# Selection of which v-projection unit pairs in the chunk-gMLP layer use the seven-product block multiplication, with the weight loads and deferred activations that follow from it

A Trainium2 kernel in Tile, reviewed for correctness before it was run.

## The reference

~~~python
import jax, jax.numpy as jnp
from jax import lax
import numpy as np
D_MODEL = 1024
BATCH = 1
SEQ = 512
DEPTH = 2
DEC_BATCH = 8
DEC_SEQ = 1
PAST_LEN = 4096
PAGE_SIZE = 128
EXPAND = 2
D_A = D_MODEL
D_B = D_MODEL
D_AB = D_A + D_B
CONV_A_WIDTH = 31
CONV_B_WIDTH = 3
D_C = EXPAND * D_MODEL
N_C_HEADS = 8
C_HEAD_DIM = D_C // N_C_HEADS
CHUNK = 128
N_EVEN = (DEPTH + 1) // 2
N_ODD = DEPTH // 2
AB_SPLITS = (D_A, 2 * D_A, 2 * D_A + D_B, 2 * D_A + 2 * D_B, 2 * D_A + 3 * D_B)
AB_IN = 2 * D_A + 3 * D_B + D_AB
C_IN = 3 * D_C
DEEPNORM_ALPHA = (2 * DEPTH) ** 0.25
DEEPNORM_BETA = (8 * DEPTH) ** -0.25
LN_EPS = 1e-5
kernel_name = "hybrid_conformer_shortconv_chunkgmlp_decode_step"
def layer_norm(x, g, b):
    xf = x.astype(jnp.float32)
    mu = jnp.mean(xf, axis=-1, keepdims=True)
    var = jnp.mean(jnp.square(xf - mu), axis=-1, keepdims=True)
    y = (xf - mu) * lax.rsqrt(var + LN_EPS) * g.astype(jnp.float32) + b.astype(jnp.float32)
    return y.astype(x.dtype)
def causal_dwconv(x, buf, w, bias):
    width = w.shape[0]
    xp = jnp.concatenate([buf.astype(x.dtype), x], axis=1)
    y = lax.conv_general_dilated(
        xp, w[:, None, :].astype(x.dtype), window_strides=(1,), padding='VALID',
        dimension_numbers=('NWC', 'WIO', 'NWC'), feature_group_count=x.shape[-1])
    if bias is not None:
        y = y + bias.astype(x.dtype)
    return y, xp[:, xp.shape[1] - (width - 1):]
def ab_mixer(x, buf_a, buf_b, w_in, conv_a_w, conv_a_b, norm_a_g, norm_a_b, conv_b_w, w_out):
    z = jnp.einsum('bld,de->ble', x, w_in)
    a_val, a_gate, b_post, c_pre, h, g = jnp.split(z, AB_SPLITS, axis=-1)
    a = a_val * jax.nn.sigmoid(a_gate)
    a, new_a = causal_dwconv(a, buf_a, conv_a_w, conv_a_b)
    a = jax.nn.silu(layer_norm(a, norm_a_g, norm_a_b))
    s, new_b = causal_dwconv(c_pre * h, buf_b, conv_b_w, None)
    bo = b_post * s
    y = jnp.concatenate([a, bo], axis=-1) * jax.nn.silu(g)
    return jnp.einsum('ble,ed->bld', y, w_out), new_a, new_b
def c_mixer(x, w_in, w_s, b_s, norm_v_g, norm_v_b, w_out):
    z = jnp.einsum('bld,de->ble', x, w_in)
    u, v, g = jnp.split(z, (D_C, 2 * D_C), axis=-1)
    u = jax.nn.gelu(u)
    v = layer_norm(jax.nn.gelu(v), norm_v_g, norm_v_b)
    bsz, seq = v.shape[0], v.shape[1]
    n_chunks = -(-seq // CHUNK)
    pad = n_chunks * CHUNK - seq
    vc = jnp.pad(v, ((0, 0), (0, pad), (0, 0))).reshape(bsz, n_chunks, CHUNK, N_C_HEADS, C_HEAD_DIM)
    w_causal = w_s * jnp.tril(jnp.ones((CHUNK, CHUNK), w_s.dtype))
    mix = jnp.einsum('hts,bnshd->bnthd', w_causal, vc) + jnp.transpose(b_s)[None, None, :, :, None]
    mix = mix.reshape(bsz, n_chunks * CHUNK, D_C)[:, :seq]
    y = u * mix * jax.nn.silu(g)
    return jnp.einsum('ble,ed->bld', y, w_out), v
def setup_inputs(seed: int = 0) -> dict:
    key = jax.random.key(seed)
    ks = jax.random.split(key, 20)
    f32 = jnp.float32
    nrm = lambda k, shape, s: jax.random.normal(k, shape, f32) * s
    return {
        "x_prompt": nrm(ks[0], (BATCH, SEQ, D_MODEL), 1.0),
        "x_sample": nrm(ks[1], (DEC_BATCH, DEC_SEQ, D_MODEL), 1.0),
        "cache_conv_a": nrm(ks[2], (N_EVEN, DEC_BATCH, CONV_A_WIDTH - 1, D_A), 0.5),
        "cache_conv_b": nrm(ks[3], (N_EVEN, DEC_BATCH, CONV_B_WIDTH - 1, D_B), 1.0),
        "w_in_ab": nrm(ks[4], (N_EVEN, D_MODEL, AB_IN), D_MODEL ** -0.5),
        "conv_a_w": nrm(ks[5], (N_EVEN, CONV_A_WIDTH, D_A), CONV_A_WIDTH ** -0.5),
        "conv_a_b": nrm(ks[6], (N_EVEN, D_A), 0.02),
        "norm_a_g": 1.0 + nrm(ks[7], (N_EVEN, D_A), 0.05),
        "norm_a_b": nrm(ks[8], (N_EVEN, D_A), 0.02),
        "conv_b_w": nrm(ks[9], (N_EVEN, CONV_B_WIDTH, D_B), CONV_B_WIDTH ** -0.5),
        "w_out_ab": nrm(ks[10], (N_EVEN, D_AB, D_MODEL), DEEPNORM_BETA * D_AB ** -0.5),
        "w_in_c": nrm(ks[11], (N_ODD, D_MODEL, C_IN), D_MODEL ** -0.5),
        "w_s_c": nrm(ks[12], (N_ODD, N_C_HEADS, CHUNK, CHUNK), CHUNK ** -0.5),
        "b_s_c": 1.0 + nrm(ks[13], (N_ODD, N_C_HEADS, CHUNK), 0.1),
        "norm_v_g": 1.0 + nrm(ks[14], (N_ODD, D_C), 0.05),
        "norm_v_b": nrm(ks[15], (N_ODD, D_C), 0.02),
        "w_out_c": nrm(ks[16], (N_ODD, D_C, D_MODEL), DEEPNORM_BETA * D_C ** -0.5),
        "ln_g": 1.0 + nrm(ks[17], (DEPTH, D_MODEL), 0.05),
        "ln_b": nrm(ks[18], (DEPTH, D_MODEL), 0.02),
    }
def reference(x_prompt, x_sample, cache_conv_a, cache_conv_b, w_in_ab, conv_a_w, conv_a_b,
              norm_a_g, norm_a_b, conv_b_w, w_out_ab, w_in_c, w_s_c, b_s_c, norm_v_g, norm_v_b,
              w_out_c, ln_g, ln_b):
    xp, xs = x_prompt, x_sample
    bp = x_prompt.shape[0]
    conv_a_p, conv_a_s, conv_b_p, conv_b_s, v_c_s = [], [], [], [], []
    for l in range(DEPTH):
        if l % 2 == 0:
            e = l // 2
            params = (w_in_ab[e], conv_a_w[e], conv_a_b[e], norm_a_g[e], norm_a_b[e], conv_b_w[e], w_out_ab[e])
            zero_a = jnp.zeros((bp, CONV_A_WIDTH - 1, D_A), xp.dtype)
            zero_b = jnp.zeros((bp, CONV_B_WIDTH - 1, D_B), xp.dtype)
            out_p, na_p, nb_p = ab_mixer(xp, zero_a, zero_b, *params)
            out_s, na_s, nb_s = ab_mixer(xs, cache_conv_a[e], cache_conv_b[e], *params)
            conv_a_p.append(na_p); conv_b_p.append(nb_p)
            conv_a_s.append(na_s); conv_b_s.append(nb_s)
        else:
            o = l // 2
            params = (w_in_c[o], w_s_c[o], b_s_c[o], norm_v_g[o], norm_v_b[o], w_out_c[o])
            out_p, _ = c_mixer(xp, *params)
            out_s, v_s = c_mixer(xs, *params)
            v_c_s.append(v_s)
        xp = layer_norm(DEEPNORM_ALPHA * xp + out_p, ln_g[l], ln_b[l])
        xs = layer_norm(DEEPNORM_ALPHA * xs + out_s, ln_g[l], ln_b[l])
    return (xp, xs, jnp.stack(conv_a_p), jnp.stack(conv_a_s), jnp.stack(conv_b_p),
            jnp.stack(conv_b_s), jnp.stack(v_c_s))
_drawn_inputs = setup_inputs
def setup_inputs(seed=0):
    import zlib
    import numpy as np
    out = dict(_drawn_inputs(seed))
    spreads = {}
    factors = {'conv_a_b': 8.0, 'norm_a_g': 8.0, 'norm_a_b': 31.193, 'b_s_c': 3.692, 'norm_v_b': 2.752}
    for name, (base, spread) in spreads.items():
        noise = np.random.default_rng([zlib.crc32(name.encode()), seed]).standard_normal(out[name].shape)
        drawn = base * np.exp(spread * noise) if base else spread * noise
        out[name] = __import__('jax').numpy.asarray(drawn.astype(out[name].dtype))
    for name, factor in factors.items():
        out[name] = (out[name] * factor).astype(out[name].dtype)
    return out
~~~

## The kernel before

This version read memory that it had not written, or went out of bounds:

~~~text
RuntimeError: Attempt to read data for sbuf tensor mv_6434 (id: 571) accessed memory that's uninitialized
~~~

~~~python
import math
from contextlib import ExitStack
import concourse.bass as bass
import concourse.tile as tile
from concourse import mybir
from concourse._compat import with_exitstack
from concourse.masks import make_identity
F32 = mybir.dt.float32
F32R = mybir.dt.float32r
BF16 = mybir.dt.bfloat16
AF = mybir.ActivationFunctionType
ALU = mybir.AluOpType
AX = mybir.AxisListType
P = 128
D = 1024
E2 = 2048
SEQ = 512
NS = 8
T = SEQ + NS
TH = T // 2
KT = 8
WA = 31
WB = 3
PADA = WA - 1
PADB = WB - 1
NH = 8
NC = 4
ALPHA = 4.0 ** 0.25
EPS = 1e-5
PA_W = 0
PA_B = 31
PA_G = 32
PA_BB = 33
PB_W = 34
LN0_G, LN0_B, LN1_G, LN1_B = 37, 38, 39, 40
NPA = 41
WSLOTS = 12
NRAW = 4
AHEAD = 10
VPAIRS = (10, 13)
FORMS_AT = (4, 5, 6, 7)
V_FINISH = 2
def _plan(text):
    return [(t[0], *map(int, t[1:])) for t in text.split()]
PLAN = (
    _plan("u01 u2 g01 g2 u34 u5 g34 g5 u67 g6 g7"),
    _plan("u01 u2 g01 g2 u34 u5 g34 g5 u67 g6 g7"),
)
CUT = 260
NWARM = 28
DVE_BIAS = (5, 7)
@with_exitstack
def decoder_kernel(
    ctx: ExitStack,
    tc: tile.TileContext,
    xT: bass.AP,
    w0: bass.AP,
    wu: bass.AP,
    cache_a: bass.AP,
    cache_b: bass.AP,
    pa_in: bass.AP,
    pv_in: bass.AP,
    wsT_in: bass.AP,
    bs_in: bass.AP,
    ws00_in: bass.AP,
    y_out: bass.AP,
    cap_out: bass.AP,
    cas_out: bass.AP,
    cbp_out: bass.AP,
    cbs_out: bass.AP,
    vs_out: bass.AP,
):
    nc = tc.nc
    const = ctx.enter_context(tc.tile_pool(name="const", bufs=1))
    slots = ctx.enter_context(tc.tile_pool(name="slots", bufs=1))
    wpool = ctx.enter_context(tc.tile_pool(name="wpool", bufs=1))
    tpool = ctx.enter_context(tc.tile_pool(name="tpool", bufs=1))
    tiny = ctx.enter_context(tc.tile_pool(name="tiny", bufs=1))
    cps = ctx.enter_context(tc.tile_pool(name="cps", bufs=2, space=bass.MemoryType.PSUM))
    zps = ctx.enter_context(tc.tile_pool(name="zps", bufs=2, space=bass.MemoryType.PSUM))
    mps = ctx.enter_context(tc.tile_pool(name="mps", bufs=2, space=bass.MemoryType.PSUM))
    spill = ctx.enter_context(tc.tile_pool(name="spill", bufs=1, space=bass.MemoryType.DRAM))
    def xs_slot(dt, name):
        return slots.tile([P, T], dt, tag="X", name=name, bufs=16)
    def y_slot(dt, name, n=T):
        return slots.tile([P, n], dt, tag="Y", name=name, bufs=17)
    def r_slot(name, dt=F32, shape=(P, T)):
        return slots.tile(list(shape), dt, tag="R", name=name, bufs=16)
    def tmp(name):
        return tpool.tile([P, T], F32, tag="T", name=name, bufs=7)
    def btmp(name):
        return tpool.tile([P, T], F32, tag="B", name=name, bufs=4)
    def zt(name):
        return zps.tile([P, 2, 512], F32, tag="z", name=name)
    def mt(name):
        return mps.tile([P, 512], F32, tag="m", name=name)
    def zh(z):
        return z[:, :, :TH]
    def two(t):
        return t.rearrange("p (a b) -> p a b", a=2)
    def hs(h):
        return slice(h * TH, (h + 1) * TH)
    def w_slot(name, shape=(P, KT, P), tag="W"):
        return wpool.tile(list(shape), F32R, tag=tag, name=name, bufs={"W": WSLOTS, "M": 3, "raw": NRAW}[tag])
    def load_raw(n):
        raw = wpool.tile([P, KT, P], F32, tag="raw", name=f"raw_{n}", bufs=NRAW)
        nc.sync.dma_start(raw, wu[n - 2])
        return raw
    class Chain:
        def __init__(self):
            self.last = None
        def add(self, make):
            if self.last is None:
                self.last = make().ins
            else:
                with tc.issue_after(self.last):
                    ins = make().ins
                self.last = ins
    casts = Chain()
    def high(out, src, n):
        if n >= 72 + min(VPAIRS, default=16):
            casts.add(lambda: nc.scalar.copy(out, src))
        else:
            nc.scalar.copy(out, src)
    def parts(n, raw, tags=("W", "W"), kind="w"):
        hi = w_slot(f"{kind}hi_{n}", tag=tags[0])
        high(hi, raw, n)
        lo = w_slot(f"{kind}lo_{n}", tag=tags[1])
        if n in BY_DMA and kind == "w":
            nc.scalar.mul(lo, raw, -1.0)
            nc.gpsimd.dma_start(lo, wu[n - 2], accum_op=ALU.add)
        else:
            nc.vector.tensor_tensor(lo, raw, hi.bitcast(F32), op=ALU.subtract)
        return hi, lo
    def load_unit(n):
        return parts(n, load_raw(n), EXTRA.get(n, ("W", "W")))
    def load_pair(n1, n2):
        r1, r2 = load_raw(n1), load_raw(n2)
        w = {}
        def part(key, src, n):
            t = w_slot(f"w{key}_{n1}", (P, 2, 4, P))
            high(t[:, 0], src, n)
            nc.vector.tensor_tensor(t[:, 1], src, t[:, 0].bitcast(F32), op=ALU.subtract)
            w[key] = lambda k: (t[:, 0, k], t[:, 1, k])
        part("a11", r1[:, :4], n1)
        nc.vector.tensor_tensor(r2[:, :4], r2[:, :4], r2[:, 4:], op=ALU.add)
        part("s1", r2[:, :4], n2)
        part("a12", r1[:, 4:], n1)
        nc.vector.tensor_tensor(r1[:, :4], r1[:, :4], r2[:, :4], op=ALU.add)
        part("s2", r1[:, :4], n1)
        part("a22", r2[:, 4:], n2)
        nc.vector.tensor_tensor(r2[:, 4:], r1[:, :4], r2[:, 4:], op=ALU.subtract)
        part("s3", r2[:, 4:], n2)
        nc.vector.tensor_tensor(r1[:, 4:], r1[:, 4:], r1[:, :4], op=ALU.add)
        part("s4", r1[:, 4:], n1)
        return w
    BY_DMA = set(range(10, 50)) | set(range(72, 78))
    EXTRA = {}
    for base in (64, 128):
        EXTRA[base + 6] = ("M", "M")
        EXTRA[base + 7] = ("M", "raw")
    JOBS = [(n,) for n in range(2, 72)]
    v = 0
    while v < 16:
        JOBS += [(72 + v, 73 + v)] if v in VPAIRS else [(72 + v,)]
        v += 2 if v in VPAIRS else 1
    def c_unit(half, tag, i):
        return 88 + 24 * half + 8 * (i // 4) + (0 if tag == "u" else 4) + i % 4
    for half in range(2):
        JOBS += [tuple(c_unit(half, tag, i) for i in ii) for tag, *ii in PLAN[half]]
        JOBS += [(88 + 24 * half + n,) for n in range(16, 24)]
    place = {job: j for j, job in enumerate(JOBS)}
    loaded = []
    def need(*job):
        j = place[job]
        ahead = lambda: sum(2 if len(q) == 1 else 7 for q in JOBS[j + 1 : len(loaded)])
        while len(loaded) < len(JOBS) and (len(loaded) <= j or ahead() < AHEAD):
            q = JOBS[len(loaded)]
            loaded.append(load_unit(*q) if len(q) == 1 else load_pair(*q))
        return loaded[j]
    def unit(n):
        return need(n)
    def mm(ps, w, ah, al, c):
        hi, lo = w
        for k in range(KT):
            for j, (a, b) in enumerate(((hi, ah), (lo, ah), (hi, al))):
                nc.tensor.matmul(
                    ps,
                    a[:, k, :],
                    b[k][:, c],
                    start=(k == 0 and j == 0),
                    stop=(k == KT - 1 and j == 2),
                )
    def halves(z):
        return [z[:, h, :] for h in range(2)]
    def mm2(z, w, ah, al, ks=range(KT)):
        hi, lo = w
        for k in ks:
            for h in range(2):
                for j, (a, b) in enumerate(((hi, ah), (lo, ah), (hi, al))):
                    nc.tensor.matmul(
                        z[h][:, :TH],
                        a[:, k, :],
                        b[k][:, hs(h)],
                        start=(k == 0 and j == 0),
                        stop=(k == KT - 1 and j == 2),
                    )
    warm = const.tile([P, P], BF16, name="warm")
    nc.vector.memset(warm, 1.0)
    wps = mt("warm")
    for j in range(NWARM):
        nc.tensor.matmul(wps[:, :P], warm, warm, start=True, stop=True)
    xh, xl = [], []
    w0h, w0l = [], []
    zg = zt("z_first")
    z0 = [[zg[:, j, :] for j in range(2)]]
    z0.append([cps.tile([P, SEQ], F32, tag="cv", name=f"z_first{j}") for j in range(2)])
    for k in range(KT):
        x = tmp(f"x_{k}")
        if k % 4 == 0:
            raw = wpool.tile([P, 4, 2, P], F32, tag="raw", name=f"raw_s{k}", bufs=NRAW)
            w0h.append(wpool.tile([P, 4, 2, P], F32R, tag="W", name=f"whi_s{k}", bufs=WSLOTS))
            w0l.append(wpool.tile([P, 4, 2, P], F32R, tag="W", name=f"wlo_s{k}", bufs=WSLOTS))
        q, j = k // 4, k % 4
        nc.sync.dma_start(raw[:, j], w0[:, k])
        cuts = 2 if k == 0 else 1
        for cut in range(cuts):
            c = slice(cut * T // cuts, (cut + 1) * T // cuts)
            nc.sync.dma_start(x[:, c], xT[:, k, c])
        h = xs_slot(F32R, f"xh_{k}")
        lo = xs_slot(F32R, f"xl_{k}")
        if k == 0:
            nc.vector.tensor_copy(w0h[q][:, j], raw[:, j])
        else:
            nc.scalar.copy(w0h[q][:, j], raw[:, j])
        nc.vector.tensor_tensor(w0l[q][:, j], raw[:, j], w0h[q][:, j].bitcast(F32), op=ALU.subtract)
        for cut in range(cuts):
            c = slice(cut * T // cuts, (cut + 1) * T // cuts)
            nc.scalar.copy(h[:, c], x[:, c])
            nc.vector.tensor_tensor(lo[:, c], x[:, c], h[:, c].bitcast(F32), op=ALU.subtract)
        xh.append(h)
        xl.append(lo)
        for m, (a, b) in enumerate(((w0h, xh), (w0l, xh), (w0h, xl))):
            for e in range(2):
                for hf in range(2):
                    nc.tensor.matmul(
                        z0[e][hf][:, :TH],
                        a[q][:, j, e, :],
                        b[k][:, hs(hf)],
                        start=(k == 0 and m == 0),
                        stop=(k == KT - 1 and m == 2),
                    )
    loaded.append(load_unit(2))
    pa = const.tile([P, KT, NPA], F32, name="pa")
    nc.sync.dma_start(pa, pa_in)
    ones_r = const.tile([P, P], F32R, name="ones_r")
    ones_d = ones_r.bitcast(F32)
    nc.gpsimd.memset(ones_d, 1.0 / D)
    ones_h = const.tile([P, P], F32, name="ones_h")
    nc.gpsimd.memset(ones_h, 2.0 / D)
    ident = const.tile([P, P], F32, name="ident")
    make_identity(nc, ident)
    eps = const.tile([P, 1], F32, name="eps")
    nc.gpsimd.memset(eps, EPS)
    neg_half = const.tile([P, NS], F32, name="neg_half")
    nc.gpsimd.memset(neg_half, -0.5)
    loaded.extend(load_unit(m) for m in range(3, 7))
    xs = []
    for j in range(2):
        t = wpool.tile([P, 4, NS, WA], F32, tag="M", name=f"xs_{j}", bufs=3)
        nc.sync.dma_start(t, cache_a[:, 4 * j : 4 * j + 4])
        xs.append(t)
    xb = tiny.tile([P, KT, NS, WB], F32, name="xb")
    nc.sync.dma_start(xb, cache_b)
    pv = const.tile([P, 2 * KT, 2], F32, name="pv")
    nc.sync.dma_start(pv, pv_in)
    ws00 = const.tile([P, NH], F32, name="ws00")
    nc.sync.dma_start(ws00, ws00_in)
    cA, sB = [], []
    apads, chs = [], []
    BG = 100000
    def one(j, name):
        if j % 2:
            return zt(name)[:, 0, :]
        return cps.tile([P, SEQ], F32, tag="cv", name=name)
    def soon():
        return tc.high_priority(3000)
    def background():
        return tc.high_priority(-BG)
    def conv_pair(pair):
        with background():
            acc = {}
            for i in pair:
                acc[i] = cps.tile([P, SEQ], F32, tag="cv", name=f"acc_{i}")
                nc.scalar.mul(acc[i], apads[i][:, 0:SEQ], pa[:, i, PA_W : PA_W + 1])
            for j in range(1, WA):
                for i in pair:
                    nc.vector.scalar_tensor_tensor(
                        acc[i],
                        apads[i][:, j : j + SEQ],
                        pa[:, i, PA_W + j : PA_W + j + 1],
                        acc[i],
                        op0=ALU.mult,
                        op1=ALU.add,
                    )
            for i in pair:
                nc.scalar.activation(
                    cA[i][:, :SEQ], acc[i], AF.Identity, bias=pa[:, i, PA_B : PA_B + 1]
                )
    n = 0
    for i in range(KT):
        if i == 0:
            z = zg
        else:
            z = zt(f"z_gate{i}")
            mm2(halves(z), unit(n), xh, xl)
        n += 1
        sg = tmp(f"sg_{i}")
        nc.scalar.activation(two(sg), zh(z), AF.Sigmoid)
        if i > 0:
            z = zt(f"z_val{i}")
            mm2(halves(z), unit(n), xh, xl)
        n += 1
        ap = y_slot(F32, f"apad_{i}", PADA + T)
        apads.append(ap)
        nc.gpsimd.memset(ap[:, :PADA], 0.0)
        if i == 0:
            for h in range(2):
                nc.vector.tensor_tensor(
                    ap[:, PADA + h * TH : PADA + (h + 1) * TH], z0[1][h][:, :TH], sg[:, hs(h)], op=ALU.mult
                )
        else:
            nc.vector.tensor_tensor(two(ap[:, PADA:]), zh(z), two(sg), op=ALU.mult)
        nc.gpsimd.tensor_copy(xs[i // 4][:, i % 4, :, PADA], ap[:, PADA + SEQ :])
        nc.gpsimd.dma_start(cap_out[:, i, :], ap[:, SEQ : SEQ + PADA])
        cA.append(r_slot(f"cA_{i}"))
        if i % 2 == 1:
            conv_pair((i - 1, i))
        z = zt(f"z_c{i}")
        mm2(halves(z), unit(n), xh, xl)
        n += 1
        c = tmp(f"c_{i}")
        nc.scalar.copy(two(c), zh(z))
        z = zt(f"z_h{i}")
        mm2(halves(z), unit(n), xh, xl)
        n += 1
        ch = y_slot(F32, f"ch_{i}", PADB + T)
        chs.append(ch)
        nc.gpsimd.memset(ch[:, :PADB], 0.0)
        nc.vector.tensor_tensor(two(ch[:, PADB:]), zh(z), two(c), op=ALU.mult)
        nc.gpsimd.tensor_copy(xb[:, i, :, PADB], ch[:, PADB + SEQ :])
        nc.gpsimd.dma_start(cbp_out[:, i, :], ch[:, SEQ : SEQ + PADB])
        s = r_slot(f"sB_{i}")
        sB.append(s)
        nc.scalar.mul(s[:, :SEQ], ch[:, 0:SEQ], pa[:, i, PB_W : PB_W + 1])
        for j in range(1, WB):
            nc.vector.scalar_tensor_tensor(
                s[:, :SEQ],
                ch[:, j : j + SEQ],
                pa[:, i, PB_W + j : PB_W + j + 1],
                s[:, :SEQ],
                op0=ALU.mult,
                op1=ALU.add,
            )
    nc.gpsimd.dma_start(cbs_out, xb)
    prodb = btmp("prodb")[:, : KT * NS * WB].rearrange("p (a b c) -> p a b c", a=KT, b=NS)
    nc.vector.tensor_tensor(
        prodb,
        xb,
        pa[:, :, None, PB_W : PB_W + WB].to_broadcast([P, KT, NS, WB]),
        op=ALU.mult,
    )
    sbs = tiny.tile([P, KT, NS], F32, name="sbs")
    nc.vector.tensor_reduce(sbs, prodb, axis=AX.X, op=ALU.add)
    for i in range(KT):
        nc.scalar.copy(sB[i][:, SEQ:], sbs[:, i, :])
    with background():
        for j in range(2):
            nc.gpsimd.dma_start(cas_out[:, 4 * j : 4 * j + 4], xs[j])
            proda = wpool.tile([P, 4, NS, WA], F32, tag="M", name=f"proda_{j}", bufs=3)
            nc.vector.tensor_tensor(
                proda,
                xs[j],
                pa[:, 4 * j : 4 * j + 4, None, PA_W : PA_W + WA].to_broadcast([P, 4, NS, WA]),
                op=ALU.mult,
            )
            cas = tiny.tile([P, 4, NS], F32, name=f"cas_{j}")
            nc.vector.tensor_reduce(cas, proda, axis=AX.X, op=ALU.add)
            for i in range(4 * j, 4 * j + 4):
                nc.scalar.activation(
                    cA[i][:, SEQ:], cas[:, i - 4 * j, :], AF.Identity, bias=pa[:, i, PA_B : PA_B + 1]
                )
    def mean_of(m, src, name):
        both = tpool.tile([P, T], F32R, tag="B", name=f"parts_{name}", bufs=4)
        nn = src.shape[-1]
        hi, lo = both[:, :nn], both[:, TH : TH + nn]
        nc.scalar.copy(hi, src)
        nc.vector.tensor_tensor(lo, src, hi.bitcast(F32), op=ALU.subtract)
        nc.tensor.matmul(m, ones_r, hi, start=True, stop=False)
        nc.tensor.matmul(m, ones_r, lo, start=False, stop=True)
    def col_stats(dst, src, func, bias=0.0):
        for h in range(2):
            m = mt("st")
            mean_of(m[:, :TH], src[:, hs(h)], f"col_{h}")
            nc.scalar.activation(dst[:, hs(h)], m[:, :TH], func, bias=bias)
    for i in range(KT):
        z = zt(f"z_post{i}")
        mm2(halves(z), unit(n), xh, xl)
        n += 1
        nc.vector.tensor_tensor(two(sB[i]), zh(z), two(sB[i]), op=ALU.mult)
    def split_y(i, g, other, tag, parts):
        h = y_slot(F32R, f"yh_{tag}{i}")
        lo = y_slot(F32R, f"yl_{tag}{i}")
        for j in range(parts):
            c = slice(j * T // parts, (j + 1) * T // parts)
            nc.vector.tensor_tensor(g[:, c], g[:, c], other[:, c], op=ALU.mult)
            nc.scalar.copy(h[:, c], g[:, c])
            nc.vector.tensor_tensor(lo[:, c], g[:, c], h[:, c].bitcast(F32), op=ALU.subtract)
        yh.append(h)
        yl.append(lo)
    def gated(br, tag):
        nonlocal n
        for i in range(KT):
            z = zt(f"z_g{tag}{i}")
            mm2(halves(z), unit(n), xh, xl)
            n += 1
            g = tmp(f"silu_{tag}{i}")
            if i == KT - 1:
                for h in range(2):
                    nc.scalar.activation(g[:, hs(h)], z[:, h, :TH], AF.Silu)
            else:
                nc.scalar.activation(two(g), zh(z), AF.Silu)
            split_y(i, g, br[i], tag, 2 if i == KT - 1 else 1)
    def norm_a():
        ssq = None
        tot = btmp("tot_a")
        nc.vector.tensor_tensor(tot, cA[0], cA[1], op=ALU.add)
        for i in range(2, KT):
            nc.vector.tensor_tensor(tot, tot, cA[i], op=ALU.add)
        mean = btmp("mean_a")
        col_stats(mean, tot, AF.Copy)
        for i in range(KT):
            nc.vector.tensor_tensor(cA[i], cA[i], mean, op=ALU.subtract)
            sq = btmp(f"sq_a{i}")
            nc.scalar.activation(sq, cA[i], AF.Square)
            if ssq is None:
                ssq = sq
            else:
                nc.vector.tensor_tensor(ssq, ssq, sq, op=ALU.add)
        rstd = btmp("rstd_a")
        col_stats(rstd, ssq, AF.Sqrt, bias=eps)
        nc.vector.reciprocal(rstd, rstd)
        for i in range(KT):
            nc.vector.tensor_tensor(cA[i], cA[i], rstd, op=ALU.mult)
            nc.scalar.activation(
                cA[i],
                cA[i],
                AF.Silu,
                scale=pa[:, i, PA_G : PA_G + 1],
                bias=pa[:, i, PA_BB : PA_BB + 1],
            )
    yh, yl = [], []
    gated(sB, "b")
    norm_a()
    res = []
    for d in range(KT):
        xr = tmp(f"xr_{d}")
        nc.sync.dma_start(xr, xT[:, d, :])
        r = r_slot(f"r_{d}")
        if d == 2:
            z = [cps.tile([P, SEQ], F32, tag="cv", name=f"z_o{d}{h}") for h in range(2)]
            mm2(z, unit(n), yh, yl)
            for h in range(2):
                nc.vector.scalar_tensor_tensor(
                    r[:, hs(h)], xr[:, hs(h)], ALPHA, z[h][:, :TH], op0=ALU.mult, op1=ALU.add
                )
        else:
            z = zt(f"z_o{d}")
            mm2(halves(z), unit(n), yh, yl)
            nc.vector.scalar_tensor_tensor(two(r), two(xr), ALPHA, zh(z), op0=ALU.mult, op1=ALU.add)
        n += 1
        res.append(r)
    yh, yl = [], []
    gated(cA, "a")
    def out_part(base, c0, c1, yh, yl, res, lnc, done, last=False, pool_sub=()):
        c = slice(c0, c1)
        nn = c1 - c0
        key = f"{base}_{c0}"
        tot = ssq = tot2 = None
        fold = KT - 1 if last else KT
        for d in range(KT):
            zb = one(d, f"z_p{key}_{d}")[:, :nn]
            mm(zb, unit(base + d), yh, yl, c)
            r = res[d][:, c]
            with soon():
                nc.vector.tensor_tensor(r, zb, r, op=ALU.add)
            if d == 1:
                tot = btmp(f"tot_{key}")[:, :nn]
                nc.vector.tensor_tensor(tot, res[0][:, c], r, op=ALU.add)
            elif d in (2, 3):
                nc.vector.tensor_tensor(tot, tot, r, op=ALU.add)
            if d < 3:
                continue
            if d == 3:
                sh = mt(f"shift_{key}")
                nc.tensor.matmul(sh[:, :nn], ones_h, tot, start=True, stop=True)
                for e in (4, 5, 0, 1, 2, 3, 6, 7):
                    nc.vector.tensor_tensor(res[e][:, c], res[e][:, c], sh[:, :nn], op=ALU.subtract)
            for e in range(4) if d == 3 else (d,):
                sq = tmp(f"sq_{key}_{e}")[:, :nn]
                nc.scalar.activation(sq, res[e][:, c], AF.Square)
                if e == 0:
                    ssq = sq
                elif e < fold:
                    nc.vector.tensor_tensor(ssq, ssq, sq, op=ALU.add)
            if d == 5:
                tot2 = btmp(f"tot2_{key}")[:, :nn]
                nc.vector.tensor_tensor(tot2, res[4][:, c], r, op=ALU.add)
            elif 5 < d < fold:
                nc.vector.tensor_tensor(tot2, tot2, r, op=ALU.add)
        def norm():
            m = mt(f"mean_{key}")
            q = mt(f"sqs_{key}")
            if last:
                nc.tensor.matmul(m[:, :nn], ones_d, tot2, start=True, stop=False)
                nc.tensor.matmul(m[:, :nn], ones_d, res[7][:, c], start=False, stop=True)
                nc.tensor.matmul(q[:, :nn], ones_d, ssq, start=True, stop=False)
                nc.tensor.matmul(q[:, :nn], ones_d, sq, start=False, stop=True)
            else:
                mean_of(m[:, :nn], tot2, f"tot_{key}")
                mean_of(q[:, :nn], ssq, f"ssq_{key}")
            msq = btmp(f"msq_{key}")[:, :nn]
            nc.scalar.activation(msq, m[:, :nn], AF.Square)
            if pool_sub:
                ms = btmp(f"ms_{key}")[:, :nn]
                nc.scalar.copy(ms, m[:, :nn])
            rstd = btmp(f"rstd_{key}")[:, :nn]
            with soon():
                nc.vector.tensor_tensor(rstd, q[:, :nn], msq, op=ALU.subtract)
                nc.scalar.activation(rstd, rstd, AF.Sqrt, bias=eps)
                nc.vector.reciprocal(rstd, rstd)
            for d in range(KT):
                r = res[d][:, c]
                if d in pool_sub:
                    nc.gpsimd.tensor_tensor(r, r, ms, op=ALU.subtract)
                else:
                    nc.vector.tensor_tensor(r, r, m[:, :nn], op=ALU.subtract)
            for d in range(KT):
                r = res[d][:, c]
                g = pa[:, d, lnc : lnc + 1]
                bias = pa[:, d, lnc + 1 : lnc + 2]
                if last:
                    if d % 4 == 0:
                        out = wpool.tile([P, 4, nn], F32, tag="raw", name=f"out_{d}", bufs=NRAW)
                    o = out[:, d % 4, :]
                    nc.vector.tensor_tensor(r, r, rstd, op=ALU.mult)
                    if d in DVE_BIAS:
                        nc.vector.tensor_scalar(o, r, g, bias, op0=ALU.mult, op1=ALU.add)
                    else:
                        nc.scalar.activation(o, r, AF.Identity, scale=g, bias=bias)
                    if d % 2 == 1:
                        e = d % 4
                        nc.sync.dma_start(y_out[:, d - 1 : d + 1, c], out[:, e - 1 : e + 1, :])
                    continue
                nc.vector.tensor_tensor(r, r, rstd, op=ALU.mult)
                nc.scalar.activation(r, r, AF.Identity, scale=g, bias=bias)
                done(d, c0, c1)
        return norm
    x1h = [None] * KT
    x1l = [None] * KT
    last_act = [None]
    def split_x1(d, c0, c1):
        c = slice(c0, c1)
        if c0 == 0:
            x1h[d] = xs_slot(F32R, f"x1h_{d}")
            x1l[d] = xs_slot(F32R, f"x1l_{d}")
        last_act[0] = nc.scalar.copy(x1h[d][:, c], res[d][:, c]).ins
        nc.vector.tensor_tensor(
            x1l[d][:, c], res[d][:, c], x1h[d][:, c].bitcast(F32), op=ALU.subtract
        )
    out_part(n, 0, TH, yh, yl, res, LN0_G, split_x1)()
    out_part(n, TH, T, yh, yl, res, LN0_G, split_x1)()
    n += KT
    NV = 2 * KT
    NVF = 6
    vt = [None] * NV
    vtok = [None] * NV
    vs = tiny.tile([P, NV, NS], F32, name="vs")
    stats = y_slot(F32, "stats", NC * NV * 6).rearrange("p (a b c) -> p a b c", a=NC, b=NV)
    def v_tok(i):
        nc.gpsimd.tensor_copy(vs[:, i, :], vt[i][:, SEQ:])
        m = mt(f"vt_{i}")
        for c in range(NC):
            nc.tensor.transpose(m[:, c * P : (c + 1) * P], vt[i][:, c * P : (c + 1) * P], ident)
        t = tmp(f"vtok_{i}")[:, :SEQ]
        nc.scalar.copy(t, m)
        for c in range(NC):
            nc.vector.bn_stats(stats[:, c, i, :], t[:, c * P : (c + 1) * P])
        vtok[i] = spill.tile([P, SEQ], F32, name=f"vd_{i}")
        nc.gpsimd.dma_start(vtok[i], t)
    xf = [[None] * 4 for _ in range(4)]
    def x_forms(k):
        b11, b12 = res[k][:, hs(0)], res[k][:, hs(1)]
        b21, b22 = res[k + 4][:, hs(0)], res[k + 4][:, hs(1)]
        full = [tmp(f"xf_{k}_{j}") for j in range(2)]
        f = [full[j // 2][:, hs(j % 2)] for j in range(4)]
        nc.vector.tensor_tensor(f[0], b11, b12, op=ALU.subtract)
        nc.vector.scalar_tensor_tensor(f[1], f[0], -1.0, b22, op0=ALU.mult, op1=ALU.subtract)
        nc.vector.tensor_tensor(f[2], b22, b12, op=ALU.subtract)
        nc.vector.scalar_tensor_tensor(f[3], f[1], -1.0, b21, op0=ALU.mult, op1=ALU.subtract)
        for j in range(4):
            t = r_slot(f"xf{j}_{k}", F32R, (P, 2, TH))
            nc.scalar.copy(t[:, 0], f[j])
            nc.vector.tensor_tensor(t[:, 1], f[j], t[:, 0].bitcast(F32), op=ALU.subtract)
            xf[j][k] = t
    def product(ps, a, b, first=False):
        for k in range(4):
            (ah, al), (bh, bl) = a(k), b(k)
            for j, (p, q) in enumerate(((ah, bh), (al, bh), (ah, bl))):
                nc.tensor.matmul(
                    ps, p, q, start=(first and k == 0 and j == 0), stop=(k == 3 and j == 2),
                    skip_group_check=True,
                )
    class Seven:
        def __init__(self, key, job, c1, c2):
            self.key, self.job, self.c1, self.c2 = key, job, c1, c2
        def x(self, half, h):
            return lambda k: (x1h[4 * half + k][:, hs(h)], x1l[4 * half + k][:, hs(h)])
        def f(self, j):
            return lambda k: (xf[j - 1][k][:, 0], xf[j - 1][k][:, 1])
        def copy(self, out, src):
            with soon():
                nc.scalar.copy(out, src)
        def add(self, out, src):
            with soon():
                nc.vector.tensor_tensor(out, out, src, op=ALU.add)
        def p1(self):
            self.w = need(*self.job)
            z = zt(f"z_{self.key}")
            self.b1, self.b2 = z[:, 0, :TH], z[:, 1, :TH]
            product(self.b1, self.w["a11"], self.x(0, 0), True)
            self.copy(self.c1[:, hs(0)], self.b1)
        def p5(self):
            product(self.b2, self.w["s1"], self.f(1), True)
        def p2(self):
            b3 = cps.tile([P, SEQ], F32, tag="cv", name=f"z_{self.key}_2")[:, :TH]
            product(b3, self.w["a12"], self.x(1, 0), True)
            self.add(self.c1[:, hs(0)], b3)
        def p6(self):
            product(self.b1, self.w["s2"], self.f(2))
            self.copy(self.c1[:, hs(1)], self.b1)
        def p7(self):
            product(self.b1, self.w["s3"], self.f(3))
            self.copy(self.c2[:, hs(1)], self.b1)
            self.add(self.c2[:, hs(1)], self.b2)
        def p4(self):
            product(self.b1, self.w["a22"], self.f(4))
            self.copy(self.c2[:, hs(0)], self.b1)
        def p3(self):
            product(self.b2, self.w["s4"], self.x(1, 1))
            self.add(self.c1[:, hs(1)], self.b2)
        def steps(self):
            self.p1()
            self.p5()
            self.p2()
            self.p6()
            yield
            self.p7()
            yield
            self.p4()
            self.p3()
    for i in range(NVF):
        z = one(i, f"z_v{i}_0")[:, :TH]
        mm(z, unit(n + i), x1h, x1l, hs(0))
        vt[i] = y_slot(F32, f"v_{i}")
        with soon():
            nc.scalar.copy(vt[i][:, hs(0)], z)
    for i in range(NVF):
        z = one(i, f"z_v{i}_1")[:, :TH]
        mm(z, unit(n + i), x1h, x1l, hs(1))
        t = vt[i]
        with tc.issue_after(last_act[0]):
            nc.scalar.activation(t[:, hs(0)], t[:, hs(0)], AF.Gelu_apprx_tanh)
        nc.scalar.activation(t[:, hs(1)], z, AF.Gelu_apprx_tanh)
        if i > 0:
            v_tok(i - 1)
        if i in FORMS_AT:
            x_forms(FORMS_AT.index(i))
    wt = wpool.tile([P, NH, P], F32, tag="M", name="wt", bufs=3)
    nc.gpsimd.dma_start(wt, wsT_in)
    bs = wpool.tile([P, NH, P], F32, tag="M", name="bs", bufs=3)
    nc.gpsimd.dma_start(bs, bs_in)
    nc.gpsimd.affine_select(
        wt, wt, pattern=[[0, NH], [1, P]], compare_op=ALU.is_ge, fill=0.0, base=0, channel_multiplier=-1
    )
    wth, wtl = [], []
    for j in range(2):
        w = wt[:, 4 * j : 4 * j + 4, :].rearrange("p a b -> p (a b)")
        wth.append(y_slot(F32R, f"wth_{j}", SEQ))
        wtl.append(y_slot(F32R, f"wtl_{j}", SEQ))
        nc.gpsimd.tensor_copy(wth[j], w)
        nc.gpsimd.tensor_tensor(wtl[j], w, wth[j].bitcast(F32), op=ALU.subtract)
    flight = [iter(()), lambda: None]
    def stop(last=False):
        for _ in flight[0]:
            if not last:
                return
    waiting = [NVF - 1]
    def tok():
        if waiting:
            v_tok(waiting.pop(0))
    def v_gelu(i, src, sign=1.0):
        nc.scalar.activation(two(vt[i]), src, AF.Gelu_apprx_tanh, scale=sign)
        waiting.append(i)
    i = NVF
    while i < NV:
        pair = i in VPAIRS
        if pair:
            for j in range(2):
                vt[i + j] = y_slot(F32, f"v_{i + j}")
            flight[0] = Seven(f"v{i}", (n + i, n + i + 1), vt[i], vt[i + 1]).steps()
            stop()
            tok()
            i += 2
            if i == NV:
                break
        z = zt(f"z_v{i}")
        for j in range(2):
            mm2(halves(z), unit(n + i), x1h, x1l, range(4 * j, 4 * j + 4))
            stop(j == 1)
            tok()
        if pair:
            v_gelu(i - 2, two(vt[i - 2]))
            v_gelu(i - 1, two(vt[i - 1]), -1.0)
        vt[i] = y_slot(F32, f"v_{i}")
        v_gelu(i, zh(z))
        if i in FORMS_AT:
            x_forms(FORMS_AT.index(i))
        i += 1
    if NV - 2 in VPAIRS:
        def last_v():
            v_gelu(NV - 2, two(vt[NV - 2]))
            v_gelu(NV - 1, two(vt[NV - 1]), -1.0)
        flight[1] = last_v
    n += NV
    mv = tiny.tile([P, NC, 2], F32, name="mv")
    rs = tiny.tile([P, NC], F32, name="rs")
    nmr = tiny.tile([P, NC], F32, name="nmr")
    mixs = tiny.tile([P, NV, NS], F32, name="mixs")
    rowsum = wpool.tile([P, NH, P], F32, tag="M", name="rowsum", bufs=3)
    def v_finish():
        while waiting:
            tok()
        for c in range(NC):
            nc.vector.bn_aggr(mv[:, c, :], stats[:, c, :, :].rearrange("p a b -> p (a b)"))
        nc.vector.tensor_scalar_add(rs, mv[:, :, 1], EPS)
        nc.gpsimd.tensor_tensor(rs, rs, neg_half[:, :NC], op=ALU.pow)
        nc.vector.scalar_tensor_tensor(nmr, mv[:, :, 0], -1.0, rs, op0=ALU.mult, op1=ALU.mult)
        for j in range(2):
            m = mt(f"rows_{j}")
            nc.tensor.matmul(m, ones_r, wth[j], start=True, stop=False)
            nc.tensor.matmul(m, ones_r, wtl[j], start=False, stop=True)
            nc.scalar.mul(
                rowsum[:, 4 * j : 4 * j + 4, :].rearrange("p a b -> p (a b)"), m, float(D)
            )
        ssum = tiny.tile([P, NS], F32, name="ssum")
        nc.vector.tensor_reduce(ssum, vs.rearrange("p a b -> p b a"), axis=AX.X, op=ALU.add)
        m = mt("vs_mean")
        nc.tensor.matmul(m[:, :NS], ones_d, ssum, start=True, stop=True)
        smean = tiny.tile([P, NS], F32, name="smean")
        nc.vector.tensor_scalar_mul(smean, m[:, :NS], 0.5)
        bc = lambda t: t[:, None, :].to_broadcast([P, NV, NS])
        nc.vector.tensor_tensor(vs, vs, bc(smean), op=ALU.subtract)
        vq = mixs
        nc.vector.tensor_tensor(vq, vs, vs, op=ALU.mult)
        qsum = tiny.tile([P, NS], F32, name="qsum")
        nc.vector.tensor_reduce(qsum, vq.rearrange("p a b -> p b a"), axis=AX.X, op=ALU.add)
        m = mt("vs_var")
        nc.tensor.matmul(m[:, :NS], ones_d, qsum, start=True, stop=True)
        srs = tiny.tile([P, NS], F32, name="srs")
        nc.vector.tensor_scalar(srs, m[:, :NS], 0.5, EPS, op0=ALU.mult, op1=ALU.add)
        nc.gpsimd.tensor_tensor(srs, srs, neg_half, op=ALU.pow)
        nc.vector.tensor_tensor(vs, vs, bc(srs), op=ALU.mult)
        pb = lambda j: pv[:, :, j : j + 1].to_broadcast([P, NV, NS])
        nc.vector.tensor_tensor(vs, vs, pb(0), op=ALU.mult)
        nc.vector.tensor_tensor(vs, vs, pb(1), op=ALU.add)
        nc.gpsimd.dma_start(vs_out, vs)
        four = lambda t: t.rearrange("p (a c) b -> p a c b", c=2)
        nc.vector.tensor_tensor(
            four(mixs), four(vs), ws00[:, :, None, None].to_broadcast([P, NH, 2, NS]), op=ALU.mult
        )
        nc.vector.tensor_tensor(
            four(mixs), four(mixs), bs[:, :, None, 0:1].to_broadcast([P, NH, 2, NS]), op=ALU.add
        )
    def fetch(i):
        t = tmp(f"vback_{i}")[:, :SEQ]
        nc.sync.dma_start(t, vtok[i])
        for c in range(NC):
            b = t[:, c * P : (c + 1) * P]
            if c < 2:
                nc.vector.tensor_scalar(
                    b, b, mv[:, c, 0:1], rs[:, c : c + 1], op0=ALU.subtract, op1=ALU.mult
                )
            else:
                nc.scalar.activation(
                    b, b, AF.Identity, scale=rs[:, c : c + 1], bias=nmr[:, c : c + 1]
                )
        return t
    def mix_unit(i, back):
        h = i // 2
        cm = tpool.tile([P, P], F32, tag="cm", name=f"cm_{i}", bufs=2)
        nc.vector.scalar_tensor_tensor(
            cm, rowsum[:, h, :], pv[:, i, 1:2], bs[:, h, :], op0=ALU.mult, op1=ALU.add
        )
        m = mt(f"mix_{i}")
        for c in range(NC):
            nc.tensor.matmul(
                m[:, c * P : (c + 1) * P], back[:, c * P : (c + 1) * P], wt[:, h, :], start=True, stop=True
            )
        t = tmp(f"mix_{i}")
        nc.vector.scalar_tensor_tensor(
            t[:, :SEQ].rearrange("p (c t) -> p c t", c=NC),
            m.rearrange("p (c t) -> p c t", c=NC),
            pv[:, i, 0:1],
            cm[:, None, :].to_broadcast([P, NC, P]),
            op0=ALU.mult,
            op1=ALU.add,
        )
        nc.gpsimd.tensor_copy(t[:, SEQ:], mixs[:, i, :])
        return t
    back = {}
    def finish(i, u, g):
        nc.vector.tensor_tensor(u, u, g, op=ALU.mult)
        split_y(i, u, mix_unit(i, back[i]), "c", 1)
    funcs = Chain()
    def follow():
        then, flight[1] = flight[1], lambda: None
        then()
    us = {}
    def gated(tag, i, t):
        if tag == "u":
            us[i] = t
        else:
            finish(i, us.pop(i), t)
    def c_item(half, k):
        tag, *idx = PLAN[half][k]
        ii = [8 * half + i for i in idx]
        job = tuple(c_unit(half, tag, i) for i in idx)
        func = {"u": AF.Gelu_apprx_tanh, "g": AF.Silu}[tag]
        if tag == "g":
            back.update((i, fetch(i)) for i in ii)
        ts = [{"u": btmp, "g": tmp}[tag](f"{tag}_{i}") for i in ii]
        def ends():
            for t, sign in zip(ts, (1.0, -1.0)):
                funcs.add(lambda: nc.scalar.activation(t, t, func, scale=sign))
            for i, t in zip(ii, ts):
                gated(tag, i, t)
        if len(job) == 2:
            stop(True)
            follow()
            flight[:] = [Seven(f"{tag}{ii[0]}", job, *ts).steps(), ends]
            stop()
            return
        z = zt(f"z_{tag}{ii[0]}")
        for j in range(2):
            mm2(halves(z), unit(*job), x1h, x1l, range(4 * j, 4 * j + 4))
            stop(j == 1)
        with soon():
            last = nc.scalar.copy(two(ts[0]), zh(z)).ins
        with tc.issue_after(last):
            follow()
            ends()
    def c_half(half):
        for k in range(len(PLAN[half])):
            c_item(half, k)
            if half == 0 and k == V_FINISH:
                v_finish()
        stop(True)
        follow()
    yh, yl = [], []
    c_half(0)
    r1 = []
    for d in range(KT):
        z = zt(f"z_q{d}")
        mm2(halves(z), unit(104 + d), yh, yl)
        r = tmp(f"r1_{d}")
        nc.vector.scalar_tensor_tensor(
            two(r), two(x1h[d].bitcast(F32)), ALPHA, zh(z), op0=ALU.mult, op1=ALU.add
        )
        nc.vector.scalar_tensor_tensor(
            r, x1l[d].bitcast(F32), ALPHA, r, op0=ALU.mult, op1=ALU.add
        )
        t = spill.tile([P, T], F32, name=f"rd_{d}")
        nc.gpsimd.dma_start(t, r)
        r1.append(t)
    yh, yl = [], []
    c_half(1)
    res = []
    for d in range(KT):
        r = r_slot(f"r2_{d}")
        nc.sync.dma_start(r, r1[d])
        res.append(r)
    n = 128
    def store(d, c0, c1):
        nc.sync.dma_start(y_out[:, d, c0:c1], res[d][:, c0:c1])
    out_part(n, 0, CUT, yh, yl, res, LN1_G, store, pool_sub=range(KT))()
    out_part(n, CUT, T, yh, yl, res, LN1_G, store, last=True, pool_sub=(3, 4, 5, 6, 7))()
def _units(w, e0, e1):
    w = w[:, e0:e1]
    n = (e1 - e0) // P
    return w.reshape(KT, P, n, P).transpose(2, 1, 0, 3)
def _chan(a, n):
    a = a.reshape(a.shape[:-1] + (n, P))
    k = a.ndim
    return a.transpose((k - 1, k - 2) + tuple(range(k - 2)))
def kernel(**inputs):
    import numpy as np
    import concourse.bacc as bacc
    from concourse.bass_utils import run_bass_kernel_spmd
    a = {k: np.asarray(v) for k, v in inputs.items()}
    x = np.concatenate([a["x_prompt"][0], a["x_sample"][:, 0]], axis=0)
    xT = _chan(x, KT)
    wab, woab = a["w_in_ab"][0], a["w_out_ab"][0]
    wc, woc = a["w_in_c"][0], a["w_out_c"][0]
    val, gate = _units(wab, 0, D), _units(wab, D, 2 * D)
    post, pre = _units(wab, 2 * D, 3 * D), _units(wab, 3 * D, 4 * D)
    hh, ga, gb = _units(wab, 4 * D, 5 * D), _units(wab, 5 * D, 6 * D), _units(wab, 6 * D, 7 * D)
    first = np.stack([gate, val, pre, hh], axis=1).reshape(4 * KT, P, KT, P)
    u, v, g = _units(wc, 0, E2), _units(wc, E2, 2 * E2), _units(wc, 2 * E2, 3 * E2)
    parts = [first, post, gb, _units(woab[D:], 0, D), ga, _units(woab[:D], 0, D), v]
    for half in range(2):
        for q in range(2):
            s = slice(8 * half + 4 * q, 8 * half + 4 * q + 4)
            parts += [u[s], g[s]]
        parts.append(_units(woc[half * D : (half + 1) * D], 0, D))
    wu = np.concatenate(parts, axis=0)
    w0 = wu[:2].transpose(1, 2, 0, 3)
    ca = _chan(a["cache_conv_a"][0], KT)
    ca = np.concatenate([ca, np.zeros(ca.shape[:3] + (1,), ca.dtype)], axis=3)
    cb = _chan(a["cache_conv_b"][0], KT)
    cb = np.concatenate([cb, np.zeros(cb.shape[:3] + (1,), cb.dtype)], axis=3)
    pa = np.concatenate(
        [
            a["conv_a_w"][0],
            a["conv_a_b"],
            a["norm_a_g"],
            a["norm_a_b"],
            a["conv_b_w"][0],
            a["ln_g"][0:1],
            a["ln_b"][0:1],
            a["ln_g"][1:2],
            a["ln_b"][1:2],
        ],
        axis=0,
    )
    pa = _chan(pa, KT)
    pv = _chan(np.concatenate([a["norm_v_g"], a["norm_v_b"]], axis=0), 2 * KT)
    wsT = a["w_s_c"][0].transpose(2, 0, 1)
    bs = np.broadcast_to(a["b_s_c"][0][None], (P, NH, P))
    ws00 = np.broadcast_to(a["w_s_c"][0][:, 0, 0][None], (P, NH))
    ins = {
        "xT": xT, "w0": w0, "wu": wu[2:], "cache_a": ca, "cache_b": cb, "pa": pa, "pv": pv,
        "wsT": wsT, "bs": bs, "ws00": ws00,
    }
    outs = {
        "y": (P, KT, T),
        "cap": (P, KT, PADA),
        "cas": (P, KT, NS, WA),
        "cbp": (P, KT, PADB),
        "cbs": (P, KT, NS, WB),
        "vs": (P, 2 * KT, NS),
    }
    nc = bacc.Bacc("TRN2", target_bir_lowering=False, num_devices=1)
    arrays, args = {}, []
    for name, arr in ins.items():
        arr = np.ascontiguousarray(arr)
        arrays[f"in_{name}"] = arr
        args.append(nc.dram_tensor(f"in_{name}", arr.shape, F32, kind="ExternalInput").ap())
    for name, shape in outs.items():
        args.append(nc.dram_tensor(f"out_{name}", shape, F32, kind="ExternalOutput").ap())
    with tile.TileContext(nc, schedule_with_timeline_sim=True) as tc:
        decoder_kernel(tc, *args)
    r = run_bass_kernel_spmd(nc, [arrays], core_ids=[0]).results[0]
    y = r["out_y"].transpose(2, 1, 0).reshape(T, D)
    back = lambda t, w: t.transpose(2, 3, 1, 0).reshape(NS, w, D)
    return (
        y[None, :SEQ],
        y[SEQ:, None, :],
        r["out_cap"].transpose(2, 1, 0).reshape(1, 1, PADA, D),
        back(r["out_cas"], WA)[None, :, 1:],
        r["out_cbp"].transpose(2, 1, 0).reshape(1, 1, PADB, D),
        back(r["out_cbs"], WB)[None, :, 1:],
        r["out_vs"].transpose(2, 1, 0).reshape(1, NS, 1, E2),
    )
~~~

## The change

The v projection of the second layer has sixteen 128-column units. Pairs of units can be multiplied with seven block products instead of eight, which saves TensorE time. This version starts pairs at units 8, 11 and 14 rather than 10 and 13, so three pairs use the scheme, each beginning only after the input forms are ready. The last pair is still open when the v loop ends, and the `last_v` closure finishes it inside the following u/g phase.

~~~diff
--- before.py
+++ after.py
@@ -36,9 +36,9 @@
 NPA = 41
 WSLOTS = 12
 NRAW = 4
 AHEAD = 10
-VPAIRS = (10, 13)
+VPAIRS = (8, 11, 14)
 FORMS_AT = (4, 5, 6, 7)
 V_FINISH = 2
 def _plan(text):
     return [(t[0], *map(int, t[1:])) for t in text.split()]
~~~

## The check

The check is the build for the chip, then a run in the instruction-level simulator with its race detector on. The run must end, and the outputs must be finite and agree with the reference within bounds. The ways it can end:

A. it passes
B. a data race: two accesses to the same memory (SBUF, PSUM or DRAM) that nothing orders, a PSUM bank conflict among them
C. a semaphore race: a wait that different increments can meet, or an increment or clear that is not ordered with a wait and can change what the wait sees
D. deadlock or hang: instructions wait on each other for ever, whether the build finds the cycle, the simulator stops, or the run times out
E. NaN or inf turns up in an output or on the way
F. wrong values: finite, but they differ from the reference by more than the check allows
G. a read of memory that was never written or still holds another tile's data, or an access out of bounds
H. the build refuses the kernel: no space, an operand or instruction that the hardware rules do not allow, or a check of the builder such as low-precision accumulation
I. the chip stops the program with an error

## The review, before the run

**Least trusted place: the statistics tile `mv` around `V_FINISH`.**
- `mv`, `rs` and `nmr` are allocated after the v loop. They are written only in `v_finish()`, by `bn_aggr(mv[:, c, :], ...)`, the `rs` add and pow, and the `nmr` op.
- They are read in `fetch(i)`: `nc.vector.tensor_scalar(b, b, mv[:, c, 0:1], rs[:, c : c + 1], ...)` for c < 2, and the ScalarE Identity with `rs`/`nmr` for c ≥ 2.
- `PLAN[0]` is `u01 u2 g01 g2 ...`, so index 0 is `u01`, index 1 is `u2` and index 2 is `g01`.
- `c_half` runs `c_item(half, k)` first, and only then `if half == 0 and k == V_FINISH: v_finish()` with `V_FINISH = 2`.
- `c_item(0, 2)` has tag `g`, so `back.update((i, fetch(i)) for i in ii)` traces `fetch(0)` and `fetch(1)` before any write of `mv`.
- Tile derives dependencies from trace order. The later `bn_aggr` is therefore ordered after these reads as a WAR, and no reordering can put the write first.
- `mv` is a `bufs=1` tile with no memset, so the first `tensor_scalar` of `fetch(0)` reads never-written bytes.
- The earlier version's message names exactly this tile. The edit changes neither `V_FINISH`, `PLAN` nor `fetch`.

**Could the new pairs fail earlier, at build?**
- Job table: units 72–79 stay single, then come (80,81), 82, (83,84), 85, (86,87). Every `need` and `unit` key used by the loop exists. `n` is 72 at the start of v, which matches.
- Input forms: `FORMS_AT = (4, 5, 6, 7)` finishes `x_forms(3)` at i = 7. The first pair starts at i = 8, so `xf` is complete.
- Weight slots: pair (86,87) is now followed directly by pair (88,89), needing 7 + 7 tiles against `WSLOTS = 12`. The second pair's later tiles wait for the first pair's matmuls. Those matmuls need only tiles allocated earlier in order, and `stop(True)` traces p7, p4 and p3 before the new `Seven`. No cycle was found.
- Raw slots: two per pair against `NRAW = 4`, freed in order by the part casts. The `casts` chain follows the same order.
- PSUM: `zps` is 2×2 banks, `cps` 2 and `mps` 2, which makes 8. The change does not alter it.
- Y slots: `vt` tiles are released after their `v_tok`. At most a handful are open, alongside `stats` and the four `wth`/`wtl` tiles, against 17.
- T slots: at `v_finish` the open tiles are `vback_0`, `vback_1` and `g_0`. `g_1` is first written later, in p7. The `vtok` temporaries get at least three slots and free themselves after their spill DMA.

**Deferred v work.** Tracing `waiting`:
- After i = 10 it is [8, 9, 10].
- After i = 13 it is [11, 12, 13].
- After the last pair starts it is [12, 13].
- `c_item(0, 0)` calls `stop(True)` and then `follow()`, so `last_v` runs after p3 completes `vt[14]` and `vt[15]`, and appends 14 and 15.
- `v_finish` drains all four with `while waiting: tok()` before `bn_aggr` and before `ssum`. No unit is lost and none is read half-done.

**Signs and numerics.** The second member of each pair gets `scale=-1.0`, as before. Only the number of seven-product v units rises, from 4 to 6, each still in hi/lo split precision. This is not a likely source of an out-of-bounds error.

**Races.** Semaphores come from Tile. The new pair reuses the same `Seven` class and accumulator discipline: `first=True` on p1 and p5 for the two banks of `z`, then accumulation. No new unordered access was found.

The seven-product extension looks sound, but the run should stop at the first read of `mv`, before any output is compared.

Chances: A 3%, B 1%, C 0.5%, D 4%, E 1%, F 1.5%, G 87%, H 1.5%, I 0.5%.

Forecast: G.

## The result

The version read memory that it had not written, or went out of bounds.

~~~text
RuntimeError: Attempt to read data for sbuf tensor nmr_6392 (id: 575) accessed memory that's uninitialized
~~~

## The repair

A later version passed the same check. Against the failing version:

~~~diff
--- before.py
+++ after.py
@@ -37,9 +37,9 @@
 WSLOTS = 12
 NRAW = 4
 AHEAD = 10
-VPAIRS = (8, 11, 14)
-FORMS_AT = (4, 5, 6, 7)
-V_FINISH = 2
+VPAIRS = (7, 10, 13)
+FORMS_AT = (3, 4, 5, 6)
+V_FINISH = 1
 def _plan(text):
     return [(t[0], *map(int, t[1:])) for t in text.split()]
 PLAN = (
~~~

## Why

The fault is a read traced before any write of the tile it reads.

`mv`, `rs` and `nmr` are allocated after the v loop, and nothing but `v_finish()` writes them. That function fills `mv` with `nc.vector.bn_aggr(mv[:, c, :], ...)`, derives `rs` from it, and writes `nmr` with `nc.vector.scalar_tensor_tensor(nmr, mv[:, :, 0], -1.0, rs, ...)`. The tiles have no memset.

They are read in `fetch(i)`. For c = 0 and 1, VectorE takes `mv[:, c, 0:1]` and `rs[:, c : c + 1]`. For c = 2 and 3, ScalarE runs `nc.scalar.activation(b, b, AF.Identity, scale=rs[:, c : c + 1], bias=nmr[:, c : c + 1])`.

`PLAN[0]` begins `u01 u2 g01`, so index 2 is the first item with tag `g`. `c_half` calls `c_item(half, k)` and only afterwards tests `if half == 0 and k == V_FINISH: v_finish()`. With `V_FINISH = 2` the order traced is:

1. `c_item(0, 0)` and `c_item(0, 1)`, both `u`, with no fetch.
2. `c_item(0, 2)`, where `back.update((i, fetch(i)) for i in ii)` traces `fetch(0)` and `fetch(1)`: four VectorE and four ScalarE reads of the statistics.
3. `v_finish()`, which writes them.

Dependencies follow trace order, so the writes wait for the reads and no schedule can put them first. One of the ScalarE reads was refused on `nmr`.

`mix_unit` does not suffer in the same way. The `ends` closure of the pair `g01` is deferred to the `follow()` in `c_item(0, 3)`, after `v_finish()`, so `rowsum` and `mixs` are written before they are read.

The version with `VPAIRS = (10, 13)` had the same `V_FINISH = 2` and stopped on `mv`. Changing the pairs to `(8, 11, 14)` left the fault in place. The message now names another of the three tiles.

In the repair, `V_FINISH = 1` removes the fault. `v_finish()` now follows `c_item(0, 1)`, so all three tiles are written before `fetch(0)` is traced. This is a cure, because the normalisation then uses real statistics. The statistics are also complete by then. With `VPAIRS = (7, 10, 13)` the last pair is 13 and 14, single unit 15 follows, and all three reach `waiting` inside the v loop. `while waiting: tok()` then drains them.

The other two lines have nothing to do with this read. `VPAIRS = (7, 10, 13)` moves the pairs, and `NV - 2 in VPAIRS` becomes false, so no `last_v` is deferred. `FORMS_AT = (3, 4, 5, 6)` goes with it: a pair starting at 7 needs `x_forms(3)` traced by i = 6.

By the trace, `V_FINISH = 1` alone would also put the writes before these reads in the failing version. `c_item(0, 0)` calls `stop(True)` and `follow()`, so `last_v` appends 14 and 15 before index 1 ends. That combination is not run.

The evidence does not settle why ScalarE's read was refused before VectorE's, or why `nmr` was named rather than `rs`, which the same instruction reads. Nor does it show whether pairs at `(8, 11, 14)` give right values, since the run stopped first.

## On a chip

By the code it would do harm: v units 0 and 1 of the prompt would be normalised with whatever bytes lay in the slots of `mv`, `rs` and `nmr`, and the result would flow into the output. No run on a chip is shown.

## The review in hindsight

The forecast and the cause were right. The deciding step was to expand `PLAN[0]` by index and set it against `c_half`: "`c_item(0, 2)` has tag `g`, so `back.update((i, fetch(i)) for i in ii)` traces `fetch(0)` and `fetch(1)` before any write of `mv`." It also noticed that the edit changed neither `V_FINISH`, `PLAN` nor `fetch`, so the earlier failure had no reason to go away.

One detail was off. The review said "the run should stop at the first read of `mv`", but the message names `nmr`. It had listed the ScalarE readers for c ≥ 2, yet took the VectorE ones to come first, apparently from code order and the earlier message. The two engines work on different columns of the fetched tile, and nothing in `fetch` orders c = 2 after c = 0, so either engine's read could be met first. The safer statement was that the first executed read of `mv`, `rs` or `nmr` would stop the run.

## What to carry to other kernels

When a plan string or index constant decides where a producer is traced, expand the plan by index and check that the producer precedes the first consumer. Check also whether the call sits before or after the item in the loop body. If a version failed on a tile and the next edit touches neither its writer, its reader nor the constant that orders them, expect the same fault, perhaps under the name of a neighbouring tile read by another engine.
